# A change to a kernel

A Trainium2 kernel in raw Bass. Each change is traced through the code before it is run; then its result is given, and at the end why.

## The inputs

From the reference program:

~~~python
D_MODEL = 1024
BATCH = 1
SEQ = 512
DEPTH = 2
DEC_BATCH = 8
DEC_SEQ = 16
PAST_LEN = 512
CHUNK = 64
MIX_WIDTH = D_MODEL
RET_HEADS = 4
RET_HEAD_DIM = 64
RET_WIDTH = RET_HEADS * RET_HEAD_DIM
FOX_HEADS = 8
FOX_HEAD_DIM = 64
FOX_WIDTH = FOX_HEADS * FOX_HEAD_DIM
CONV_DIM = MIX_WIDTH - RET_WIDTH - FOX_WIDTH
CONV_W = 3
FFN_CONV_W = 3
D_FF = 256 * ((8 * D_MODEL // 3 + 255) // 256)
FOX_QBLOCK = 128
ROPE_BASE = 10000.0
NORM_EPS = 1e-6
PROJ_SIZES = (RET_WIDTH,) * 4 + (FOX_WIDTH,) * 3 + (FOX_HEADS,) + (CONV_DIM,) * 3
PROJ_DIM = sum(PROJ_SIZES)
kernel_name = "hybrid_streaming_retention_fox_conv"
_drawn_inputs = setup_inputs
def setup_inputs(seed: int = 0) -> dict:
    key = jax.random.key(seed)
    ks = jax.random.split(key, 24)
    f32 = jnp.float32
    nrm = lambda k, shape, sc: jax.random.normal(k, shape, f32) * sc
    return {
        "x_prompt": nrm(ks[0], (BATCH, SEQ, D_MODEL), 1.0),
        "x_sample": nrm(ks[1], (DEC_BATCH, DEC_SEQ, D_MODEL), 1.0),
        "cache_fox_k": nrm(ks[2], (DEPTH, DEC_BATCH, PAST_LEN, FOX_HEADS, FOX_HEAD_DIM), 1.0),
        "cache_fox_v": nrm(ks[3], (DEPTH, DEC_BATCH, PAST_LEN, FOX_HEADS, FOX_HEAD_DIM), 1.0),
        "cache_fox_logf": jax.nn.log_sigmoid(jax.random.uniform(ks[4], (DEPTH, DEC_BATCH, PAST_LEN, FOX_HEADS), f32, 1.0, 6.0)),
        "state_ret": nrm(ks[5], (DEPTH, DEC_BATCH, RET_HEADS, RET_HEAD_DIM, RET_HEAD_DIM), 0.3),
        "state_conv": nrm(ks[6], (DEPTH, DEC_BATCH, CONV_W - 1, CONV_DIM), 1.0),
        "state_ffn_conv": nrm(ks[7], (DEPTH, DEC_BATCH, FFN_CONV_W - 1, D_FF), 1.0),
        "norm_mix": 1.0 + nrm(ks[8], (DEPTH, D_MODEL), 0.02),
        "w_in": nrm(ks[9], (DEPTH, D_MODEL, PROJ_DIM), D_MODEL ** -0.5),
        "ret_gn_gain": 1.0 + nrm(ks[10], (DEPTH, RET_WIDTH), 0.02),
        "fox_q_gain": 1.0 + nrm(ks[11], (DEPTH, FOX_HEADS, FOX_HEAD_DIM), 0.02),
        "fox_k_gain": 1.0 + nrm(ks[12], (DEPTH, FOX_HEADS, FOX_HEAD_DIM), 0.02),
        "fox_f_bias": jax.random.uniform(ks[13], (DEPTH, FOX_HEADS), f32, 1.0, 6.0),
        "conv_w": nrm(ks[14], (DEPTH, CONV_W, CONV_DIM), CONV_W ** -0.5),
        "w_out": nrm(ks[15], (DEPTH, MIX_WIDTH, D_MODEL), MIX_WIDTH ** -0.5),
        "norm_ffn": 1.0 + nrm(ks[16], (DEPTH, D_MODEL), 0.02),
        "w_gate": nrm(ks[17], (DEPTH, D_MODEL, D_FF), D_MODEL ** -0.5),
        "w_up": nrm(ks[18], (DEPTH, D_MODEL, D_FF), D_MODEL ** -0.5),
        "ffn_conv_w": nrm(ks[19], (DEPTH, FFN_CONV_W, D_FF), FFN_CONV_W ** -0.5),
        "w_down": nrm(ks[20], (DEPTH, D_FF, D_MODEL), D_FF ** -0.5),
    }
def setup_inputs(seed=0):
    import zlib
    import numpy as np
    out = dict(_drawn_inputs(seed))
    spreads = {}
    factors = {'ret_gn_gain': 6.532, 'fox_q_gain': 8.0, 'fox_k_gain': 2.873}
    for name, (base, spread) in spreads.items():
        noise = np.random.default_rng([zlib.crc32(name.encode()), seed]).standard_normal(out[name].shape)
        drawn = base * np.exp(spread * noise) if base else spread * noise
        out[name] = __import__('jax').numpy.asarray(drawn.astype(out[name].dtype))
    for name, factor in factors.items():
        out[name] = (out[name] * factor).astype(out[name].dtype)
    return out
~~~

## The kernel

This version passes the check below. Parts that the changes do not touch are left out, as marked.

~~~python
from contextlib import ExitStack
import numpy as np
import concourse.bass as bass
from concourse import mybir
F32 = mybir.dt.float32
F32R = mybir.dt.float32r
BF16 = mybir.dt.bfloat16
ACT = mybir.ActivationFunctionType
ALU = mybir.AluOpType
X = mybir.AxisListType.X
P = 128
D = 1024
KT = D // P
SEQ, NB, NS, PAST = 512, 8, 16, 512
NTOK = SEQ + NB * NS
TT = NTOK // P
TP = SEQ // P
TS = TP
DEPTH = 2
RH, HD, FH = 4, 64, 8
RW, FW, CW = RH * HD, FH * HD, 256
DFF = 2816
PAIRS = DFF // 256
# ... lines 24 to 34 left out
SLOTS = 3
FL, CC, CH, CB, WO, G0 = 4, 22, 24, 26, 28, 36
C0 = 2
SLABS = G0 + 4 + 6 * (PAIRS - 1) + 2
LOOP0 = G0 + 4
DLAST = SLABS - 2
# ... lines 41 to 47 left out
NCONST = _at
# ... lines 49 to 85 left out
class Banks:
    def __init__(self, full, free):
        self.full, self.free = full, free
# ... lines 89 to 92 left out
        assert key not in self.jobs
        self.jobs[key] = (bank, self.n[bank], self.per)
        self.n[bank] += 1
    def loop(self, times, jobs):
        per = [0] * 8
        for _, bank in jobs:
            per[bank] += 1
        self.per = per
        for key, bank in jobs:
            self.job(key, bank)
        for b in range(8):
            self.n[b] += (times - 1) * per[b]
        self.per = None
    def count(self, key, l, it):
        bank, before, per = self.jobs[key]
        v = l * self.n[bank] + (before + 1)
        return v if per is None else v + it * per[bank]
    def bank(self, key):
        return self.jobs[key][0]
    def wait_room(self, eng, key, l, it=None):
        eng.wait_ge(self.free[self.bank(key)], self.count(key, l, it))
    def wait_full_before(self, eng, key, l, it=None):
        eng.wait_ge(self.full[self.bank(key)], self.count(key, l, it) - 1)
    def wait_full(self, eng, key, l, it=None):
        eng.wait_ge(self.full[self.bank(key)], self.count(key, l, it))
    def wait_taken(self, eng, key, l, it=None):
        eng.wait_ge(self.free[self.bank(key)], self.count(key, l, it) + 1)
    def wait_all_taken(self, eng, keys, l):
        last = {self.bank(key): key for key in sorted(keys, key=lambda key: self.jobs[key][1])}
        for key in last.values():
# ... lines 123 to 129 left out
def fox_units():
    return [(h, qb) for h in range(FH) for qb in range(TP)]
D_BANKS = (4, 5, 6, 7, 4, 5, 6, 7, 4, 5)
U_BANKS = (6, 7, 4, 5)
STEPS = 3
def batch_jobs(tag, ahead, now):
    jobs = []
    if ahead is not None:
        jobs += [(("kt", tag, p), p % 2) for p in range(4)]
        jobs += [(("ss", tag), 2 + ahead), (("sn", tag), 4)]
# ... lines 140 to 147 stand in the diff
        for g in range(2):
            j(("hT", 0, t, g), (2 * t + g) % 3)
# ... lines 150 to 193 left out
    for key, b in batch_jobs("pro", 0, None):
        j(key, b)
    banks.loop(STEPS, batch_jobs("b0", 1, 0) + batch_jobs("b1", 0, 1))
    for key, b in batch_jobs("p6", 1, 0) + batch_jobs("p7", None, 1):
        j(key, b)
    for n in range(2 * TT):
        j(("wo", n // TT, n % TT), n % 8)
    for t in range(TT):
        for g in range(2):
            j(("hT", 1, t, g), 4 + (2 * t + g) % 4)
    for i in range(4):
# ... lines 205 to 215 stand in the diff
def build(nc, a):
    with ExitStack() as ctx:
        sems = {}
        def sem(name):
            sems[name] = ctx.enter_context(nc.semaphore(name))
            return sems[name]
        bank = [ctx.enter_context(nc.psum_tensor(f"bank{i}", [P, 512], F32)) for i in range(8)]
        B = Banks([sem(f"full{i}") for i in range(8)], [sem(f"free{i}") for i in range(8)])
# ... lines 224 to 245 left out
        const = own("const", [P, NCONST])
# ... lines 247 to 278 left out
        (fqT, fkT, fv, guhi, gulo, gact) = region(
            [("fqT", [P, 4, NTOK], F32), ("fkT", [P, 4, NTOK], F32), ("fv", [P, TT, FW], F32)],
            [("guhi", [P, 2, NTOK], F32R), ("gulo", [P, 2, NTOK], F32R), ("gact", [P, 2, NY], F32)])
# ... lines 282 to 307 left out
        NM, RSUM, REC = 420, 452, 484
# ... lines 309 to 314 stand in the diff
        y_stored = sem("y_stored")
        pool_const = sem("pool_const")
        sel_ready = sem("sel_ready")
        raw_in = [sem(f"raw_in{i}") for i in range(SLOTS)]
# ... lines 319 to 322 left out
        gains_in = sem("gains_in")
# ... lines 324 to 329 left out
        x_done = sem("x_done")
# ... lines 331 to 360 left out
        stores = sem("stores")
# ... lines 362 to 394 left out
        STORES = 14
        HIS, CATS = 9, 2
        def wait_used(eng, n, l, it=None):
            if it is not None:
                j = n
                if j < 0:
                    assert j == -1
                    eng.wait_ge(B.full[B.bank(("d", "loop", 0, 1))], B.count(("d", "loop", 0, 1), l, it) - 1)
                elif j in (0, 4):
                    eng.wait_ge(slab_used, l * USED + it * 2 + (USED0 + 1 + j // 4))
                else:
                    key = {1: ("g", "loop", 1, 1), 2: ("d", "loop", 0, 4), 3: ("d", "loop", 1, 4)}[j]
                    B.wait_full(eng, key, l, it)
            elif n >= 0:
                if n in used_index:
                    eng.wait_ge(slab_used, l * USED + used_index[n] + 1)
                else:
                    B.wait_full(eng, final[n], l)
        def wait_k_stored(eng, t, l):
            half = t % 2
            eng.wait_ge(k_stored[half], l * (16 * ((TT + 1 - half) // 2)) + 16 * (t // 2 + 1))
        def slot(n):
            return n % SLOTS
        LPS = SLABS // SLOTS
        def wait_loaded(eng, n, l, it=None):
            v = l * (16 * LPS) + 16 * (n // SLOTS + 1)
            eng.wait_ge(raw_in[slot(n)], v if it is None else v + it * 32)
# ... lines 422 to 427 left out
        def apart(eng):
            eng.sem_inc(parted, 1)
        block = ctx.enter_context(nc.Block())
        def load_x(eng, t):
            src = a["x_prompt"][0, t * P:(t + 1) * P, :] if t < TP else a["x_sample"].rearrange("b s d -> (b s) d")
            eng.dma_start(x[:, t, :], src).then_inc(x_in[t], 16)
# ... lines 434 to 441 stand in the diff
                sp.wait_ge(lo_split, nth(n, l, it, 1))
                apart(sp)
                dst = raw[:, slot(n), 0:width(n)].rearrange("p (k n) -> p k n", k=src.shape[1])
                sp.dma_start(dst, src).then_inc(raw_in[slot(n)], 16)
            def slab_src(n, l):
                w = a["w_in"]
                if n in (FL, FL + 1):
                    return w_tile(w, l, 4 * (n - FL), 4, COL_FL, FH)
                if n < CC:
                    c, i = divmod(n if n < FL else n - C0, 4)
                    return w_tile(w, l, 2 * i, 2, 512 * c, 512)
                if n < WO:
                    c, i = divmod(n - CC, 2)
                    return w_tile(w, l, 4 * i, 4, COL_CONV + CW * (1, 2, 0)[c], CW)
                if n < G0:
                    c, i = divmod(n - WO, 4)
                    return w_tile(a["w_out"], l, 2 * i, 2, 512 * c, 512)
                w, i = (a["w_gate"], n - G0) if n < G0 + 2 else (a["w_up"], n - G0 - 2)
                return w_tile(w, l, 4 * i, 4, 0, 256)
# ... lines 461 to 463 left out
            def down_src(l, it, c):
                v = a["w_down"][bass.ds(l, 1), bass.ds(it * 256, 256) if it is not None else
                                slice((PAIRS - 1) * 256, DFF), :]
# ... lines 467 to 472 left out
            def load_v(l, b, u):
                sp.dma_start(vb[:, u], vview[bass.ds(l * NB + b, 1)].rearrange("o p k n -> p (o k) n"))\
# ... lines 475 to 484 stand in the diff
                sp.dma_start(rows[0:16, 0:CW], one("state_conv").rearrange("o b w c -> (o b w) c")).then_inc(rows_in, 16)
                sp.dma_start(rows[0:16, CW:], one("state_ffn_conv").rearrange("o b w c -> (o b w) c")).then_inc(rows_in, 16)
                sp.dma_start(rows[16:19, 0:CW], one("conv_w").rearrange("o w c -> (o w) c")).then_inc(rows_in, 16)
                sp.dma_start(rows[16:19, CW:], one("ffn_conv_w").rearrange("o w c -> (o w) c")).then_inc(rows_in, 16)
# ... lines 489 to 494 stand in the diff
                    for par in range(2):
# ... lines 496 to 504 stand in the diff
                    sp.dma_start(a["p_ret"][bass.ds(l, 1)].rearrange("o b h d e -> (o b h d) e")
                                 [P * hp:P * hp + P, :], pst[:, hp, :]).then_inc(stores, 16)
                sp.wait_ge(s_new, l + 1)
                for hp in range(2):
                    for par in range(2):
                        sp.dma_start(a["s_ret"][bass.ds(l, 1)].rearrange("o b h d e -> h d (o b) e")[2 * hp + par],
                                     s0[64 * par:64 * par + 64, hp, :].rearrange("d (b e) -> d b e", b=NB))\
                            .then_inc(stores, 16)
# ... lines 513 to 522 left out
                sp.dma_start(a["p_fox_logf"][bass.ds(l, 1)].rearrange("o b (t p) h -> p (o b t) h", p=P),
                             lf[:, 0:TP, :]).then_inc(stores, 16)
                sp.dma_start(a["s_fox_logf"][bass.ds(l, 1)].rearrange("o b s h -> (o b s) h"),
                             lf[:, TS, :]).then_inc(stores, 16)
                for t in range(TT):
                    sp.wait_ge(fn_ready, l * (2 * TT) + TT + t + 1)
                    if t < TP:
                        dst = a["p_fox_k"][bass.ds(l, 1)].rearrange("o b s h d -> (o b s) (h d)")[t * P:(t + 1) * P, :]
                    else:
                        dst = a["s_fox_k"][bass.ds(l, 1)].rearrange("o b s h d -> (o b s) (h d)")
                    sp.dma_start(dst, n2[:, t % 2, :]).then_inc(k_stored[t % 2], 16)
# ... lines 534 to 536 left out
                sp.dma_start(a["p_fox_v"][bass.ds(l, 1)].rearrange("o b (t p) h d -> p (o b t) (h d)", p=P),
                             fv[:, 0:TP, :]).then_inc(stores, 16)
                sp.dma_start(a["s_fox_v"][bass.ds(l, 1)].rearrange("o b s h d -> (o b s) (h d)"),
                             fv[:, TS, :]).then_inc(stores, 16)
# ... lines 541 to 543 left out
                sp.wait_ge(stores, l * (16 * STORES) + 16 * 10)
# ... lines 545 to 556 left out
                sp.dma_start(gains[:, :], one("norm_ffn").to_broadcast([P, D])).then_inc(gains_in, 16)
                for n in range(31, LOOP0):
                    load(n, l, slab_src(n, l))
                with sp.Fori(0, PAIRS - 1) as it:
                    for j in range(6):
                        src = (up_src(a["w_gate"], l, it, j) if j < 2 else down_src(l, it, j - 2) if j < 4
                               else up_src(a["w_up"], l, it, j - 4))
# ... lines 564 to 573 stand in the diff
                sp.wait_ge(gu_ready, l * PAIRS + PAIRS)
                apart(sp)
# ... lines 576 to 593 stand in the diff
                pool.sem_inc(B.free[b], 1)
            pool.sem_inc(lo_split, SLOTS)
            pool.sem_inc(x_done, 2 * TT)
            pool.memset(mhalf[:, :], -0.5)
            pool.memset(lfx[:, :, :], 0.0)
# ... lines 599 to 605 stand in the diff
                pool.tensor_tensor(col(rs, n), col(var, n), mhalf[:, 0:n], ALU.pow).then_inc(done, 1)
            def norm(which, l):
                for t in range(TT):
# ... lines 609 to 616 stand in the diff
                for t in range(TT):
                    pool.wait_ge(rot_ready, l * TT + t + 1)
# ... lines 619 to 658 left out
                def queries(b, u):
                    for par in range(2):
                        dst = qbd[64 * par:64 * par + 64, u, :].rearrange("p (c s) -> p c s", c=4)[:, :, 16 * par:16 * par + 16]
# ... lines 662 to 671 left out
                B.wait_taken(pool, ("fs", FH - 1, TP - 1), l)
# ... lines 673 to 701 left out
                pool.wait_ge(gconv, l * (2 * PAIRS) + 2)
                apart(pool)
                ffn_last(2)
                with pool.Fori(0, PAIRS - 1) as it:
                    ffn_pads(it * 2 + 4)
                    pool.wait_ge(gconv, l * (2 * PAIRS) + it * 2 + 4)
                    apart(pool)
                    ffn_last(it * 2 + 4)
        @block.scalar
        def _(act):
            split_to = [0]
            def split(n, l, it=None):
                wait_loaded(act, n, l, it)
# ... lines 715 to 721 stand in the diff
                wait_used(act, j - SLOTS, l, it)
                split(LOOP0 + j, l, it)
            def norm(which, l, splits):
                for t in range(TT + 1):
                    if t < TT:
                        act.wait_ge(x_in[t], 16)
                        act.wait_ge(x_done, l * (2 * TT) + (which * TT + TT + t + 1))
                        if t >= 2:
                            B.wait_full(act, ("hT", which, t - 2, 1), l)
                        act.activation(xn[:, t % 2, :], x[:, t, :], ACT.Square, accum_out=col(SS + t)).then_inc(sumsq, 1)
                    if t > 0:
                        for g in range(2):
                            B.wait_full(act, ("hT", which, t - 1, g), l)
                            act.activation(hhi[:, 4 * g:4 * g + 4, (t - 1) * P:t * P],
                                           bank[B.bank(("hT", which, t - 1, g))][:, :].rearrange("p (k n) -> p k n", k=4),
                                           ACT.Copy).then_inc(h_hi, 1)
                    if t in splits:
                        upto(splits[t], l)
            act.wait_ge(x_in[0], 16)
            for t in range(2, TT):
# ... lines 742 to 748 stand in the diff
                    src = bank[B.bank(key)][:, :] if view is None else view(bank[B.bank(key)])
# ... lines 750 to 756 stand in the diff
                for half in range(2):
                    evac(("fl", half), flr[:, half * HALF:(half + 1) * HALF], l, view=lambda b: b[0:FH, 0:HALF])
                upto(C0 + 6, l)
                def turned(name, dst, n, l):
                    for t in range(TT):
                        evac((name, t), dst[:, :, t * P:(t + 1) * P], l, view=quad)
                        if t in (1, 3):
                            upto(n + t - 1, l)
                turned("rt", rT, C0 + 7, l)
                for t in range(TT):
# ... lines 767 to 769 left out
                    act.activation(rv[:, t, :], bk[:, 0:256], ACT.Copy).then_inc(B.free[B.bank(("c", 1, t))], 1)
# ... lines 771 to 815 left out
                for n in range(NU + 3):
                    if n < NU:
# ... lines 818 to 826 left out
                        act.activation(pf[:, n % 3, 0:N], bank[B.bank(key)][:, 0:N], ACT.Exp, bias=col(NM + n),
                                       accum_out=col(RSUM + n)).then_inc(B.free[B.bank(key)], 1)
# ... lines 829 to 844 left out
                def step(tag, ahead, now, nb, it=None):
# ... lines 846 to 850 left out
                    if ahead is not None:
                        act.wait_ge(smax, nb)
                        o = SB + 8 * ahead
                        for key, c0, n_, acc in ((("ss", tag), 0, 512, 3), (("sn", tag), 512, P, 4)):
                            act.activation(ps[:, ahead, c0:c0 + n_], bank[B.bank(key)][:, 0:n_], ACT.Exp, bias=col(o + 2),
                                           accum_out=col(o + acc)).then_inc(B.free[B.bank(key)], 1)
                step("pro", 0, None, l * NB + 1)
                with act.Fori(0, STEPS) as it:
                    step("b0", 1, 0, l * NB + it * 2 + 2, it)
                    step("b1", 0, 1, l * NB + it * 2 + 3, it)
                step("p6", 1, 0, l * NB + NB)
# ... lines 862 to 869 stand in the diff
                        key = ("g", tag, ft, half)
# ... lines 871 to 878 left out
                        ins.then_inc(B.free[B.bank(key)], 1)
# ... lines 880 to 887 left out
                with act.Fori(0, PAIRS - 1) as it:
                    split_loop(2, l, it)
                    B.wait_room(act, ("d", "loop", 0, 1), l, it)
                    act.activation(guhi[:, :, :], gu[:, :, :], ACT.Copy).then_inc(gu_hi, 1)
                    split_loop(3, l, it)
                    act.wait_ge(glast, l * PAIRS + it + 1)
                    gate("loop", it)
                    split_loop(4, l, it)
                    silu(l * (2 * PAIRS) + it * 2 + 2, [0])
                    split_loop(5, l, it)
                    silu(l * (2 * PAIRS) + it * 2 + 2, [1])
                    for j in (6, 7):
                        split_loop(j, l, it)
                B.wait_room(act, ("d", "end", 0, 1), l)
                act.activation(guhi[:, :, :], gu[:, :, :], ACT.Copy).then_inc(gu_hi, 1)
                for g in range(6):
# ... lines 904 to 910 stand in the diff
            def split(n, l, it=None):
                dve.wait_ge(hi_split, nth(n, l, it))
                s_, w_ = slot(n), width(n)
                dve.tensor_tensor(wlo[:, s_, 0:w_], raw[:, s_, 0:w_], whi[:, s_, 0:w_].bitcast(F32),
                                  ALU.subtract).then_inc(lo_split, 1)
            def upto(n, l):
                while split_to[0] <= n:
                    split(split_to[0], l)
                    split_to[0] += 1
            def lo(out, full_, hi):
                return dve.tensor_tensor(out, full_, hi.bitcast(F32), ALU.subtract)
            def norm(which, l, splits, before=lambda t: None):
                for t in range(TT + 1):
                    before(t)
                    if t < TT:
                        if t == 0:
                            dve.wait_ge(gains_in, l * 32 + 16 * (which + 1))
                        dve.wait_ge(rstd, l * (2 * TT) + which * TT + t + 1)
                        dve.scalar_tensor_tensor(out=xn[:, t % 2, :], in0=x[:, t, :], scalar=col(RS + t), in1=gains[:, :],
                                                 op0=ALU.mult, op1=ALU.mult).then_inc(xn_ready, 1)
                    if t > 0:
                        for g in range(2):
                            key = ("hT", which, t - 1, g)
                            dve.wait_ge(h_hi, l * (4 * TT) + which * (2 * TT) + 2 * (t - 1) + g + 1)
                            lo(hlo[:, 4 * g:4 * g + 4, (t - 1) * P:t * P],
                               bank[B.bank(key)][:, :].rearrange("p (k n) -> p k n", k=4),
                               hhi[:, 4 * g:4 * g + 4, (t - 1) * P:t * P]).then_inc(B.free[B.bank(key)], 1)
                    if t in splits:
# ... lines 939 to 954 stand in the diff
                    dve.drain()
# ... lines 956 to 965 left out
                    dve.tensor_tensor(tb[:, :, 1, :], xh[:, :, 0, :], sin.to_broadcast([P, 8, 32]),
                                      ALU.mult).then_inc(B.free[B.bank(key)], 1)
# ... lines 968 to 974 left out
                    dve.tensor_tensor(nv[:, :, 1, :], tav[:, :, 1, :], tb[:, :, 1, :], ALU.add).then_inc(rot_ready, 1)
# ... lines 976 to 982 left out
                dve.tensor_tensor(lf[:, :, :], bank[B.bank("flT")][:, 0:40].rearrange("p (t h) -> p t h", t=TT),
                                  fbias[:, :].unsqueeze(1).to_broadcast([P, TT, FH]), ALU.add).then_inc(B.free[B.bank("flT")], 1)
                for n, (h, jb) in enumerate(ret_units()):
# ... lines 986 to 988 left out
                    dve.tensor_tensor(ptr[:, n % 3, 0:N], bank[B.bank(key)][:, 0:N], decp[:, h, 0:N],
                                      ALU.mult).then_inc(B.free[B.bank(key)], 1)
                dve.tensor_tensor(qw[:, :, :], rT[:, 0:2, SEQ:], K("qdec").rearrange("p (c n) -> p c n", c=2),
                                  ALU.mult).then_inc(qw_ready, 1)
                for par in range(2):
                    key = f"rss{par}"
                    B.wait_full(dve, key, l)
                    dve.tensor_tensor(ptr[:, 1, :].rearrange("p (c r n) -> p c r n", c=2, r=2)[:, :, par, :],
                                      bank[B.bank(key)][:, 0:2 * P].rearrange("p (c n) -> p c n", c=2),
                                      decs[:, :, :].rearrange("p (c r) n -> p c r n", r=2)[:, :, par, :],
                                      ALU.mult).then_inc(B.free[B.bank(key)], 1)
# ... lines 1000 to 1009 left out
                for hp in range(2):
                    key = f"rds{hp}"
                    dve.scalar_tensor_tensor(out=s0[:, hp, :], in0=s0[:, hp, :], scalar=K("g16")[:, hp:hp + 1],
                                             in1=bank[B.bank(key)][:, :], op0=ALU.mult,
                                             op1=ALU.add).then_inc(B.free[B.bank(key)], 1)
# ... lines 1015 to 1024 left out
                for key, g0, n in srcs:
                    dve.tensor_tensor(gnd[:, g0:g0 + n, :], group(key, n),
                                      col(GM + g0, n).unsqueeze(2).to_broadcast([P, n, HD]),
                                      ALU.subtract).then_inc(B.free[B.bank(key)], 1)
# ... lines 1029 to 1031 left out
                dve.tensor_reduce(col(GV, 20), gnsq[:, :, :], X, ALU.add).then_inc(gn_v, 1)
# ... lines 1033 to 1039 left out
                for c in (2, 3):
# ... lines 1041 to 1044 left out
                    for t in range(TT + 1):
                        if t < TT:
                            dve.wait_ge(fsq, l * (2 * TT) + i * TT + t + 1)
                            dve.tensor_reduce(col(FSS[i] + 8 * t, 8), heads(tA[:, t % 2, :]), X, ALU.add).then_inc(fss, 1)
                        if t > 0:
                            s_ = t - 1
                            key = ("c", c, s_)
                            dve.drain()
                            dve.wait_ge(frs, l * (2 * TT) + i * TT + s_ + 1)
                            dve.tensor_tensor(heads(n1[:, :]), heads(bank[B.bank(key)][:, :]),
                                              col(FRS[i] + 8 * s_, 8).unsqueeze(2).to_broadcast([P, FH, HD]),
                                              ALU.mult).then_inc(B.free[B.bank(key)], 1)
                            dve.drain()
                            if s_ >= 2:
                                B.wait_full(dve, ("qT" if c == 2 else "kT", s_ - 2), l)
                                if c == 3:
                                    wait_k_stored(dve, s_ - 2, l)
# ... lines 1062 to 1066 left out
                            dve.tensor_tensor(n2[:, s_ % 2, :], n1[:, :], gain[:, :], ALU.mult).then_inc(fn_ready, 1)
# ... lines 1068 to 1146 left out
                for i in range(4):
# ... lines 1148 to 1150 left out
                    mul_bank(in_padded(upad), key, plain(ccs)).then_inc(B.free[B.bank(key)], 1)
# ... lines 1152 to 1157 left out
                for i in range(4):
                    key = ("cb_", i // 2, i % 2)
                    B.wait_full(dve, key, l)
                    mul_bank(plain(oc), key, conv_out(ycv)).then_inc(B.free[B.bank(key)], 1)
                units = fox_units()
                NU = len(units)
                for n in range(NU + 4):
# ... lines 1165 to 1182 left out
                    if n >= 4:
                        h, qb = units[n - 4]
                        if h % 2 and qb == TP - 1:
                            key = ("fo", h // 2)
                            dve.wait_ge(cat_hi, l * HIS + 2 + h // 2)
                            lo(hlo[:, 2 + h // 2, 0:SEQ], bank[B.bank(key)][:, :],
                               hhi[:, 2 + h // 2, 0:SEQ]).then_inc(B.free[B.bank(key)], 1)
                for g in range(3):
# ... lines 1191 to 1193 left out
                    lo(hlo[:, 0:2, 256 * g:256 * g + w_], bank[B.bank(key)][:, :].rearrange("p (r c) -> p r c", r=2)[:, :, 0:w_],
                       hhi[:, 0:2, 256 * g:256 * g + w_]).then_inc(B.free[B.bank(key)], 1)
                def step(tag, ahead, now, b, it=None):
                    if ahead is not None:
                        for p_ in (1, 3):
                            key = ("kt", tag, p_)
                            B.wait_full(dve, key, l, it)
                            dve.tensor_copy(kT[:, p_, :], bank[B.bank(key)][:, :]).then_inc(B.free[B.bank(key)], 1)
                    if now is not None:
                        key = ("pt", tag, 1)
                        B.wait_full(dve, key, l, it)
                        dve.tensor_copy(pTs[:, now, 512:640], bank[B.bank(key)][:, 0:P]).then_inc(B.free[B.bank(key)], 1)
# ... lines 1206 to 1219 left out
                    if now is not None:
# ... lines 1221 to 1226 left out
                        ins.then_inc(B.free[B.bank(key)], 1)
# ... lines 1228 to 1235 left out
                lo(hlo[:, 2:6, SEQ:], os_[:, :, :], hhi[:, 2:6, SEQ:]).then_inc(cat_lo, 1)
                def add(key, c, t, it=None):
# ... lines 1238 to 1254 stand in the diff
                        dve.drain()
                        for i in range(4):
                            B.wait_taken(dve, ("g", tag, i // 2, i % 2), l, it)
                        dve.wait_ge(gpad_hist, l * PAIRS + 1 if it is None else l * PAIRS + it + 2)
                    conv(gact, gpad, ft, lambda j: ftap[:, ft, j:j + 1]).then_inc(gconv, 1)
                def product(wait, done):
                    dve.drain()
                    dve.wait_ge(gsilu, done)
                    for i in range(4):
                        wait(i)
                        mul_bank(plain(gu), ("u", "pro", i // 2, i % 2), conv_out(gact)).then_inc(B.free[U_BANKS[i]], 1)
# ... lines 1266 to 1269 left out
                with dve.Fori(0, PAIRS - 1) as it:
                    product(lambda i: B.wait_full_before(dve, ("d", "loop", 0, U_BANKS[i] - 4), l, it),
                            l * (2 * PAIRS) + it * 2 + 2)
                    split(LOOP0 + 2, l, it)
                    dve.wait_ge(gu_hi, l * PAIRS + it + 1)
                    lo(gulo[:, :, :], gu[:, :, :], guhi[:, :, :]).then_inc(gu_ready, 1)
                    split(LOOP0 + 3, l, it)
                    gate_conv("loop", 0, it)
                    split(LOOP0 + 4, l, it)
                    for n in range(2 * TT):
                        add(("d", "loop", n // TT, n % TT), n // TT, n % TT, it)
                        if n == 4:
                            split(LOOP0 + 5, l, it)
                    dve.drain()
                    gate_conv("loop", 1, it)
                    split(LOOP0 + 6, l, it)
                    split(LOOP0 + 7, l, it)
                product(lambda i: B.wait_full_before(dve, ("d", "end", 0, U_BANKS[i] - 4), l),
# ... lines 1288 to 1297 stand in the diff
            identb = maskb[:, 0:P]
# ... lines 1299 to 1306 left out
            def ready(n, l, it=None):
                pe.wait_ge(lo_split, nth(n, l, it, SLOTS + 1))
            def wait_h(which, l, t):
                for g in range(2):
                    B.wait_taken(pe, ("hT", which, t, g), l)
            def tm_slab(n, i, last_, acts, nk, kbase, keys, l, it=None, tiles=range(TT)):
                ready(n, l, it)
                s_ = slot(n)
                hi, lo_ = acts
                for t in tiles:
                    out = bank[B.bank(keys[t])][:, :]
                    if i == 0:
                        B.wait_room(pe, keys[t], l, it)
                    for k in range(nk):
                        ts = slice(t * P, t * P + P)
                        ins = mm3(out, hi[:, kbase + k, ts], lo_[:, kbase + k, ts], whi[:, s_, 512 * k:512 * k + 512],
                                  wlo[:, s_, 512 * k:512 * k + 512], i == 0 and k == 0, last_ and k == nk - 1)
                    if last_:
                        fill(ins, keys[t])
                if not last_ and t == TT - 1:
                    ins.then_inc(slab_used, 1)
            def fm_job(n0, keys, l, it=None, parts=(0, 1)):
                for i in parts:
                    ready(n0 + i, l, it)
                    s_ = slot(n0 + i)
# ... lines 1332 to 1352 left out
            def norm(which, l, after):
                for t in range(TT):
                    pe.wait_ge(xn_ready, l * (2 * TT) + which * TT + t + 1)
                    for g in range(2):
                        key = ("hT", which, t, g)
                        bk = bank[B.bank(key)]
                        transposes(key, [(bk[:, k * P:k * P + P], xn[:, t % 2, (4 * g + k) * P:(4 * g + k + 1) * P])
                                         for k in range(4)], l)
                    after(t)
            def turn(name, src, t, l):
# ... lines 1363 to 1368 stand in the diff
                for i, tiles in ((0, range(3)), (1, range(3)), (0, range(3, TT)), (1, range(3, TT)), (2, range(TT)), (3, range(TT))):
                    tm_slab(C0 + 4 * c + i, i, i == 3, (hhi, hlo), 2, 2 * i, [("c", c, t) for t in range(TT)], l, tiles=tiles)
                    if TS in tiles:
# ... lines 1372 to 1386 stand in the diff
                    chunk0(i, l)
# ... lines 1388 to 1390 left out
                for i in range(2):
                    ready(FL + i, l)
                    s_ = slot(FL + i)
# ... lines 1394 to 1600 left out
                def out_slab(n, l, tiles=range(TT)):
                    c, i = divmod(n, 4)
                    tm_slab(WO + n, i, i == 3, (hhi, hlo), 2, 2 * i, [("wo", c, t) for t in range(TT)], l, tiles=tiles)
                pe.wait_ge(cat_lo, l * CATS + 1)
                B.wait_all_taken(pe, [("fo", p_) for p_ in range(4)] + [("orT", g) for g in range(3)], l)
                for n in range(SLOTS - 1):
                    out_slab(n, l, range(TP))
                step("p7", None, 1, NB - 1)
                out_slab(SLOTS - 1, l, range(TP))
# ... lines 1610 to 1620 stand in the diff
                    if t >= TP - 1:
                        gate_part(t - (TP - 1), 0)
                norm(1, l, first_half)
                for t in (TP - 1, TS):
# ... lines 1625 to 1627 left out
                fm_job(G0 + 2, [("u", "pro", i // 2, i % 2) for i in range(4)], l)
                def down(first, tag, it=None):
                    for c in range(2):
                        tm_slab(first + c, 0, True, (guhi, gulo), 2, 0, [("d", tag, c, t) for t in range(TT)], l, it)
                with pe.Fori(0, PAIRS - 1) as it:
                    fm_job(LOOP0, [("g", "loop", i // 2, i % 2) for i in range(4)], l, it)
                    pe.wait_ge(gu_ready, l * PAIRS + it + 1)
                    down(LOOP0 + 2, "loop", it)
                    fm_job(LOOP0 + 4, [("u", "loop", i // 2, i % 2) for i in range(4)], l, it)
                pe.wait_ge(glast, l * PAIRS + PAIRS)
                for g in range(6):
# ... lines 1639 to 1645 stand in the diff
OUTS = (("y_prompt", (1, SEQ, D)), ("y_sample", (NB, NS, D)),
        ("p_fox_k", (DEPTH, 1, SEQ, FH, HD)), ("p_fox_v", (DEPTH, 1, SEQ, FH, HD)), ("p_fox_logf", (DEPTH, 1, SEQ, FH)),
        ("p_ret", (DEPTH, 1, RH, HD, HD)), ("p_conv", (DEPTH, 1, 2, CW)), ("p_ffn", (DEPTH, 1, 2, DFF)),
        ("s_fox_k", (DEPTH, NB, NS, FH, HD)), ("s_fox_v", (DEPTH, NB, NS, FH, HD)), ("s_fox_logf", (DEPTH, NB, NS, FH)),
        ("s_ret", (DEPTH, NB, RH, HD, HD)), ("s_conv", (DEPTH, NB, 2, CW)), ("s_ffn", (DEPTH, NB, 2, DFF)))
def kernel(**inputs):
# ... lines 1652 to 1655 left out
    c_tables, c_decay, c_masks = tables()
    arrays = {name: np.ascontiguousarray(inputs[name]) for name in INS}
    arrays.update(c_tables=c_tables, c_decay=c_decay, c_masks=c_masks.astype(ml_dtypes.bfloat16))
# ... lines 1659 to 1666 left out
~~~

## The check

Each version is built for the chip and then run in the instruction-level simulator with its race detector on. The run must end, and the outputs must be finite and agree with the reference within bounds. A version can fail by a data race, a semaphore race, a deadlock, NaN or inf, wrong values, a read of memory that it has not written, or a refusal by the build. The simulator fills memory that was never written with NaN and refuses most reads of bytes that still belong to an earlier tile. The race detector takes semaphore waits and drains, with what follows from them, as order. Queue order serves between TensorE's matmuls and transposes, except in the row-tile case below; on another engine it does not order a compute instruction's write after an earlier compute instruction's read, whatever the distance. It also counts as data races, when nothing orders them, two engines on one PSUM bank and 32-partition quadrant, reads included; two matmuls from different row tiles of one tiling mode into one bank and quadrant; and two Pool instructions in which different Q7 cores both read or both write the same 16 partitions, the cores being counted from each operand's start partition. A wait on an engine's compute instruction covers its earlier compute instructions. Most reads of SBUF or PSUM bytes last written under another tensor's name are refused, padding included.

## Change 1, to the kernel above

~~~diff
--- before.py
+++ after.py
@@ -140,8 +140,10 @@
     if now is not None:
         jobs += [(("pt", tag, 0), 6), (("pt", tag, 1), 7), (("so", tag), 5)]
     return jobs
-def down_jobs(tag):
-    return [(("d", tag, nc, t), D_BANKS[5 * nc + t]) for nc in range(2) for t in range(TT)]
+def down_jobs():
+    return [(("d", "loop", nc, t), D_BANKS[5 * nc + t]) for nc in range(2) for t in range(TT)]
+def end_jobs():
+    return [(("d", "end", nc, t), 3 + (2 * t + nc) % 5) for t in range(TT) for nc in range(2)]
 def plan_banks(banks):
     j = banks.job
     for t in range(TT):
@@ -205,11 +207,11 @@
         j(("g", "pro", i // 2, i % 2), i)
     for i in range(4):
         j(("u", "pro", i // 2, i % 2), U_BANKS[i])
-    banks.loop(PAIRS - 1, [(("g", "loop", i // 2, i % 2), i) for i in range(4)] + down_jobs("loop")
+    banks.loop(PAIRS - 1, [(("g", "loop", i // 2, i % 2), i) for i in range(4)] + down_jobs()
                + [(("u", "loop", i // 2, i % 2), U_BANKS[i]) for i in range(4)])
     for g in range(6):
         j(("last", g), g % 4)
-    for key, b in down_jobs("end"):
+    for key, b in end_jobs():
         j(key, b)
 def token_pieces(half):
     return [(0, HALF, 0)] if half == 0 else [(0, SEQ - HALF, HALF), (SEQ - HALF, HALF, None)]
@@ -309,6 +311,7 @@
         SB = 516
         def col(c, n=1, rows_=P):
             return small[0:rows_, c:c + n]
+        ident_in = sem("ident_in")
         consts_in = sem("consts_in")
         masks_in = sem("masks_in")
         x_in = [sem(f"x_in{t}") for t in range(TT)]
@@ -434,8 +437,7 @@
         @block.sync
         def _(sp):
             load_x(sp, 0)
-            sp.dma_start(const[:, :], a["c_tables"]).then_inc(consts_in, 16)
-            load_x(sp, 1)
+            sp.dma_start(const[:, 0:P], a["c_tables"][:, 0:P]).then_inc(ident_in, 16)
             def w_tile(w, l, k, nk, c, n):
                 return w[bass.ds(l, 1)].rearrange("o (k p) n -> p (o k) n", p=P)[:, k:k + nk, c:c + n]
             def load(n, l, src, it=None):
@@ -475,10 +477,13 @@
                     .then_inc(v_in[u], 16)
             def first_loads(l, layer):
                 sp.dma_start(gains[:, :], a["norm_mix"][bass.ds(layer, 1)].to_broadcast([P, D])).then_inc(gains_in, 16)
+                if l == 0:
+                    load_x(sp, 1)
                 for n in range(SLOTS):
                     load(n, l, slab_src(n, layer))
             first_loads(0, 0)
-            with sp.Fori(0, DEPTH) as l:
+            sp.dma_start(const[:, P:], a["c_tables"][:, P:]).then_inc(consts_in, 16)
+            for l in range(DEPTH):
                 def one(name):
                     return a[name][bass.ds(l, 1)]
                 sp.dma_start(fbias[:, :], one("fox_f_bias").to_broadcast([P, FH])).then_inc(foxg_in, 16)
@@ -489,6 +494,8 @@
                 sp.dma_start(fqg[:, :], one("fox_q_gain").rearrange("o h d -> o (h d)").to_broadcast([P, FW])).then_inc(foxg_in, 16)
                 sp.dma_start(fkg[:, :], one("fox_k_gain").rearrange("o h d -> o (h d)").to_broadcast([P, FW])).then_inc(foxg_in, 16)
                 sp.dma_start(gng[:, :], one("ret_gn_gain").to_broadcast([P, RW])).then_inc(foxg_in, 16)
+                for n in range(3, 6):
+                    load(n, l, slab_src(n, l))
                 sp.dma_start(decp[:, :, :], a["c_decay"][:, 0:RH * SEQ]).then_inc(dec_in, 16)
                 sp.dma_start(decs[:, :, :], a["c_decay"][:, RH * SEQ:]).then_inc(dec_in, 16)
                 for hp in range(2):
@@ -496,9 +503,7 @@
                         sp.dma_start(s0[64 * par:64 * par + 64, hp, :].rearrange("d (b e) -> d b e", b=NB),
                                      one("state_ret").rearrange("o b h d e -> h d (o b) e")[2 * hp + par])\
                             .then_inc(s0_in, 16)
-                for n in range(3, 10):
-                    load(n, l, slab_src(n, l))
-                for n in range(10, 14):
+                for n in range(6, 14):
                     load(n, l, slab_src(n, l))
                 B.wait_taken(sp, "rst", l)
                 for hp in range(2):
@@ -564,10 +569,10 @@
                         load(LOOP0 + j, l, src, it)
                 for c in range(2):
                     load(DLAST + c, l, down_src(l, None, c))
-                assert DEPTH == 2
-                B.wait_full(sp, ("g", "loop", 1, 1), l, PAIRS - 2)
-                apart(sp)
-                first_loads(l + 1, DEPTH - 1 - l)
+                if l + 1 < DEPTH:
+                    B.wait_full(sp, ("g", "loop", 1, 1), l, PAIRS - 2)
+                    apart(sp)
+                    first_loads(l + 1, l + 1)
                 for g in range(2, 6):
                     B.wait_taken(sp, ("last", g), l)
                     apart(sp)
@@ -576,18 +581,19 @@
                 for k_, (p_, s_), c0, c1 in ((0, ("p_conv", "s_conv"), 0, CW), (1, ("p_ffn", "s_ffn"), CW, CW + DFF)):
                     sp.dma_start(a[p_][bass.ds(l, 1)].rearrange("o b w c -> (o b w) c"), lrows[0:2, c0:c1]).then_inc(stores, 16)
                     sp.dma_start(a[s_][bass.ds(l, 1)].rearrange("o b w c -> (o b w) c"), lrows[2:18, c0:c1]).then_inc(stores, 16)
-                sp.wait_ge(stores, l * (16 * STORES) + 16 * STORES)
-                wait_k_stored(sp, TT - 2, l)
-                wait_k_stored(sp, TT - 1, l)
-                apart(sp)
-            sp.wait_ge(x_done, 2 * TT * (DEPTH + 1))
-            for t in range(TP):
-                sp.dma_start(a["y_prompt"][0, t * P:(t + 1) * P, :], x[:, t, :]).then_inc(y_stored, 16)
-            sp.dma_start(a["y_sample"].rearrange("b s d -> (b s) d"), x[:, TS, :]).then_inc(y_stored, 16)
+                if l + 1 < DEPTH:
+                    sp.wait_ge(stores, l * (16 * STORES) + 16 * STORES)
+                    wait_k_stored(sp, TT - 2, l)
+                    wait_k_stored(sp, TT - 1, l)
+                    apart(sp)
+            for t in range(TT):
+                sp.wait_ge(x_done, 2 * TT * DEPTH + TT + t + 1)
+                dst = a["y_prompt"][0, t * P:(t + 1) * P, :] if t < TP else a["y_sample"].rearrange("b s d -> (b s) d")
+                sp.dma_start(dst, x[:, t, :]).then_inc(y_stored, 16)
+            sp.wait_ge(stores, DEPTH * 16 * STORES)
+            wait_k_stored(sp, TT - 2, DEPTH - 1)
+            wait_k_stored(sp, TT - 1, DEPTH - 1)
             sp.wait_ge(y_stored, 16 * TT)
-            sp.wait_ge(gains_in, 16 * (2 * DEPTH + 1))
-            for s_ in range(SLOTS):
-                sp.wait_ge(raw_in[s_], 16 * (LPS * DEPTH + 1))
         @block.gpsimd
         def _(pool):
             for b in range(8):
@@ -599,7 +605,6 @@
             pool.memset(ncp[:, :].bitcast(F32), 0.0)
             pool.memset(small[:, :], 0.0)
             pool.drain().then_inc(pool_const, 1)
-            pool.wait_ge(consts_in, 16)
             def rsqrt(ss, var, rs, n, scale, done):
                 pool.tensor_scalar(col(var, n), col(ss, n), scale, EPS, ALU.mult, ALU.add)
                 pool.drain()
@@ -609,8 +614,9 @@
                     pool.wait_ge(sumsq, l * (2 * TT) + which * TT + t + 1)
                     apart(pool)
                     rsqrt(SS + t, VAR + t, RS + t, 1, 1.0 / D, rstd)
-            with pool.Fori(0, DEPTH) as l:
+            for l in range(DEPTH):
                 norm(0, l)
+                pool.wait_ge(consts_in, 16)
                 pool.wait_ge(foxg_in, l * 64 + 64)
                 apart(pool)
                 pool.tensor_scalar(fqg[:, :], fqg[:, :], HD ** -0.5, None, ALU.mult)
@@ -715,7 +721,12 @@
                 act.activation(whi[:, slot(n), 0:width(n)], raw[:, slot(n), 0:width(n)], ACT.Copy).then_inc(hi_split, 1)
             def upto(n, l):
                 while split_to[0] <= n:
-                    wait_used(act, split_to[0] - SLOTS, l)
+                    if split_to[0] >= SLOTS or l == 0:
+                        wait_used(act, split_to[0] - SLOTS, l)
+                    elif split_to[0] == 0:
+                        B.wait_full(act, ("u", "loop", 1, 1), l - 1, PAIRS - 2)
+                    else:
+                        B.wait_full(act, ("d", "end", split_to[0] - 1, TT - 1), l - 1)
                     split(split_to[0], l)
                     split_to[0] += 1
             def split_loop(j, l, it):
@@ -742,7 +753,7 @@
                 load_x(act, t)
             act.dma_start(maskb[:, :], a["c_masks"]).then_inc(masks_in, 16)
             act.wait_ge(pool_const, 1)
-            with act.Fori(0, DEPTH) as l:
+            for l in range(DEPTH):
                 split_to[0] = 0
                 def evac(key, out, l, it=None, view=None):
                     B.wait_full(act, key, l, it)
@@ -750,7 +761,7 @@
                     act.activation(out, src, ACT.Copy).then_inc(B.free[B.bank(key)], 1)
                 def quad(b):
                     return b[:, :].rearrange("p (c n) -> p c n", c=4)
-                norm(0, l, {0: 1, 1: 2})
+                norm(0, l, {0: 1, 1: 2} if l == 0 else {0: 0, 2: 1, 3: 2})
                 upto(FL + 1, l)
                 evac("taps", taps[:, :, :], l, view=lambda b: b[:, 0:NCT * NTAP].rearrange("p (c n) -> p c n", c=NCT))
                 upto(C0 + 4, l)
@@ -862,8 +873,8 @@
                 step("p7", None, 1, None)
                 B.wait_taken(act, ("so", "p7"), l)
                 act.activation(hhi[:, 2:6, SEQ:], os_[:, :, :], ACT.Copy).then_inc(cat_hi, 1)
-                upto(G0 + 1, l)
-                norm(1, l, {1: G0 + 2})
+                upto(G0 - 1, l)
+                norm(1, l, {0: G0, 2: G0 + 1, 3: G0 + 2})
                 def gate(tag, it=None):
                     for i in range(4):
                         ft, half = i // 2, i % 2
@@ -904,7 +915,6 @@
                     B.wait_full(act, ("last", g), l)
                     act.activation(lrows[:, g * 512:(g + 1) * 512], bank[B.bank(("last", g))][0:NLAST, :],
                                    ACT.Copy).then_inc(B.free[B.bank(("last", g))], 1)
-                B.wait_full(act, ("d", "end", 1, 4), l)
         @block.vector
         def _(dve):
             split_to = [0]
@@ -939,16 +949,30 @@
                         upto(splits[t], l)
             def heads(ap, n=FH):
                 return ap.rearrange("p (h d) -> p h d", h=n)
-            dve.wait_ge(consts_in, 16)
+            def add_last(t, l):
+                for c in range(2):
+                    key = ("d", "end", c, t)
+                    B.wait_full(dve, key, l)
+                    dve.tensor_tensor(x[:, t, 512 * c:512 * c + 512], x[:, t, 512 * c:512 * c + 512],
+                                      bank[B.bank(key)][:, :], ALU.add).then_inc(B.free[B.bank(key)], 1)
+                dve.drain().then_inc(x_done, 1)
+            dve.wait_ge(ident_in, 16)
             dve.wait_ge(pool_const, 1)
             ident = K("ident")
             dve.tensor_tensor(small[:, 536:544], ident[:, 0:8], ident[:, 32:40], ALU.add)
             dve.drain()
             dve.tensor_copy(sel[:, :, :], small[:, 536:544].unsqueeze(2).to_broadcast([P, FH, P])).then_inc(sel_ready, 1)
-            with dve.Fori(0, DEPTH) as l:
+            for l in range(DEPTH):
                 split_to[0] = 0
-                norm(0, l, {0: 1, 1: 2})
+                def complete_last(t):
+                    for t_ in (0, 1) if t == 0 else range(t + 1, min(t + 2, TT)):
+                        add_last(t_, l - 1)
+                if l == 0:
+                    norm(0, l, {0: 1, 1: 2})
+                else:
+                    norm(0, l, {0: 0, 2: 1, 3: 2}, complete_last)
                 upto(C0 + 5, l)
+                dve.wait_ge(consts_in, 16)
                 cs = K("cs").rearrange("p (t s d) -> p t s d", t=TT, s=2)
                 for t in range(TT):
                     key = ("c", 0, t)
@@ -1238,17 +1262,17 @@
                     B.wait_full(dve, key, l, it)
                     dve.tensor_tensor(x[:, t, 512 * c:512 * c + 512], x[:, t, 512 * c:512 * c + 512],
                                       bank[B.bank(key)][:, :], ALU.add).then_inc(B.free[B.bank(key)], 1)
-                for c in range(2):
-                    upto(WO + 4 * c + 5, l)
-                    for t in range(TT if c == 0 else 0):
-                        add(("wo", c, t), c, t)
-                        if t == 1:
-                            upto(WO + 6, l)
+                upto(WO + 5, l)
+                for t in range(TT):
+                    add(("wo", 0, t), 0, t)
+                    if t == 1:
+                        upto(WO + 6, l)
+                upto(WO + 7, l)
                 def complete(t):
                     for t_ in (0, 1) if t == 0 else range(t + 1, min(t + 2, TT)):
                         add(("wo", 1, t_), 1, t_)
                         dve.drain().then_inc(x_done, 1)
-                norm(1, l, {1: G0 + 2}, complete)
+                norm(1, l, {0: G0, 2: G0 + 1, 3: G0 + 2}, complete)
                 upto(G0 + 3, l)
                 def gate_conv(tag, ft, it=None):
                     if ft == 0:
@@ -1288,10 +1312,9 @@
                         l * (2 * PAIRS) + 2 * PAIRS)
                 dve.wait_ge(gu_hi, l * PAIRS + PAIRS)
                 lo(gulo[:, :, :], gu[:, :, :], guhi[:, :, :]).then_inc(gu_ready, 1)
-                for n in range(2 * TT):
-                    add(("d", "end", n // TT, n % TT), n // TT, n % TT)
-                    if n >= TT:
-                        dve.drain().then_inc(x_done, 1)
+                if l + 1 == DEPTH:
+                    for t in range(TT):
+                        add_last(t, l)
         @block.tensor
         def _(pe):
             ident = K("ident")
@@ -1363,6 +1386,9 @@
                 key = (name, t)
                 bk = bank[B.bank(key)]
                 transposes(key, [(bk[:, k * P:k * P + P], src[:, k * P:k * P + P]) for k in range(4)], l)
+            def down_end(t, l):
+                for c in range(2):
+                    tm_slab(DLAST + c, 0, True, (guhi, gulo), 2, 0, [("d", "end", c, t_) for t_ in range(TT)], l, tiles=[t])
             def chunk0(i, l, tiles=range(TT)):
                 tm_slab(i, i, i == 3, (hhi, hlo), 2, 2 * i, [("c", 0, t) for t in range(TT)], l, tiles=tiles)
             def chunk(c, l, name, ready_):
@@ -1372,15 +1398,17 @@
                         for t in TURNS.get(i, ()):
                             ready_(t)
                             turn(name, n2[:, t % 2, :], t, l)
-            pe.wait_ge(consts_in, 16)
+            pe.wait_ge(ident_in, 16)
             pe.wait_ge(pool_const, 1)
             pe.wait_ge(sel_ready, 1)
-            with pe.Fori(0, DEPTH) as l:
+            for l in range(DEPTH):
                 def first_slabs(t):
-                    if t > 0:
-                        wait_h(0, l, t - 1)
+                    if l > 0 and t < 2:
+                        down_end(3 + t, l - 1)
+                    for t_ in () if t == 0 or (l > 0 and t == 1) else (0, 1) if l > 0 and t == 2 else (t - 1,):
+                        wait_h(0, l, t_)
                         for i in range(2):
-                            chunk0(i, l, [t - 1])
+                            chunk0(i, l, [t_])
                 norm(0, l, first_slabs)
                 first_slabs(TT)
                 for i in (2, 3):
@@ -1610,11 +1638,18 @@
                 pe.wait_ge(cat_lo, l * CATS + CATS)
                 for n in range(SLOTS):
                     out_slab(n, l, [TS])
-                for n in range(SLOTS, 8):
+                for n in range(SLOTS, 6):
                     out_slab(n, l)
+                def out_end(t):
+                    for n in (6, 7):
+                        out_slab(n, l, [t])
+                for t in range(3):
+                    out_end(t)
                 def gate_part(i, half):
                     fm_job(G0, [("g", "pro", ft, half) for ft in range(2)], l, parts=(i,))
                 def first_half(t):
+                    if t < 2:
+                        out_end(3 + t)
                     if t == TP - 1:
                         for t_ in range(TP - 1):
                             wait_h(1, l, t_)
@@ -1639,7 +1674,8 @@
                     bk = bank[B.bank(("last", g))]
                     transposes(("last", g), [(bk[0:NLAST, k * P:(k + 1) * P], last[:, 4 * g + k, :]) for k in range(4)], l)
                 pe.wait_ge(gu_ready, l * PAIRS + PAIRS)
-                down(DLAST, "end")
+                for t in range(TT if l + 1 == DEPTH else 3):
+                    down_end(t, l)
 INS = ("x_prompt", "x_sample", "cache_fox_k", "cache_fox_v", "cache_fox_logf", "state_ret", "state_conv",
        "state_ffn_conv", "norm_mix", "w_in", "ret_gn_gain", "fox_q_gain", "fox_k_gain", "fox_f_bias", "conv_w",
        "w_out", "norm_ffn", "w_gate", "w_up", "ffn_conv_w", "w_down")
~~~

### Trace

1. The diff, in order.
- `down_jobs` now plans only "loop"; `end_jobs` puts ("d","end",nc,t) in bank 3 + (2t+nc)%5, with t outermost.
- `ident_in` is new. The constants load as `const[:, 0:P]` and `const[:, P:]`, and `load_x(sp, 1)` moves into `first_loads`.
- The layer loops become Python loops. SP loads slabs 3 to 5 before the decay and `s0` loads.
- The next-layer `first_loads` and the store waits become conditional, and y is stored per tile on `x_done`.
- Pool and DVE wait on `consts_in` later; PE waits on `ident_in`.
- ACT's `upto` waits on named jobs for the first three slabs of layer 1, and the norm splits are spread out. ACT's final ("d","end",1,4) wait goes.
- DVE defers the last down adds into the next norm as `add_last`.
- PE gains `down_end` and `out_end`, interleaved with the norms.

2. The end plan, run out. Indices (nc,t): (0,0) bank 3, (1,0) bank 4, (0,1) bank 5, (1,1) bank 6, (0,2) bank 7, (1,2) bank 3, (0,3) bank 4, (1,3) bank 5, (0,4) bank 6, (1,4) bank 7. Each of banks 3 to 7 holds two end jobs. The old plan had ("d","end",0,t) in banks 4, 5, 6, 7, 4. Two unchanged lines name end keys as stand-ins for banks: ACT's `B.wait_room(act, ("d", "end", 0, 1), l)` and DVE's `("d", "end", 0, U_BANKS[i] - 4)`.

3. Does ACT's stand-in still mean the same? ("d","end",0,1) was in bank 5 and is still there, first among that bank's end jobs. Its predecessor is ("u","loop",1,1), since `U_BANKS[3]` is 5 and the "last" jobs use banks 0 to 3. Room means that DVE took the last up product, so `gu` is complete before `guhi` is written. This closes.

4. DVE's final product runs `for i in range(4): wait(i)` with `wait_full_before`, that is full[bank] >= count - 1: every earlier job in the key's bank must be full. The intent is that the up job in bank `U_BANKS[i]` is full. By hand:
- i=0: U bank 6, key ("d","end",0,2), now bank 7. It is first there, so the wait asks for up job 1, a later PE fill than up job 0. The order suffices.
- i=1: U bank 7, key ("d","end",0,3), now bank 4. Before it in bank 4 stands ("d","end",1,0), which `end_jobs` emits second.
- i=2: U bank 4, key ("d","end",0,0), now bank 3, preceded by ("last",3).
- i=3: U bank 5, key ("d","end",0,1), bank 5, preceded by up job 3.

5. Does i=1 really require the fill of ("d","end",1,0)? `job` stores `self.n[bank]` before incrementing it. If bank 4's count is N before the end jobs, ("d","end",1,0) gets before = N and ("d","end",0,3) gets N+1. In layer 0 `count` gives N+2, since `self.per` is None outside the loop, and `wait_full_before` asks for full[4] >= N+1. The Nth fill is the last loop up job in bank 4; fill N+1 is the end job ("d","end",1,0). The old key ("d","end",0,3) was first in bank 7, where count - 1 was exactly the up job's fill.

6. Who makes that fill, and when? On PE, `tm_slab(DLAST + 1, 0, True, ...)` ends with `fill(ins, keys[t])`, called from `down_end(0, l)`. Before it stands `pe.wait_ge(gu_ready, l * PAIRS + PAIRS)`, value 11 in layer 0. The loop gives ten increments of `gu_ready`, one per trip; the eleventh comes from `lo(gulo[:, :, :], gu[:, :, :], guhi[:, :, :]).then_inc(gu_ready, 1)`, which stands after the final `product` on the same DVE queue.

7. Could another increment of full[4] satisfy it? The "last" jobs fill banks 0 to 3 only, and the next layer's jobs come later on PE. The loop's bank-4 fills are the counted N. DVE therefore waits for PE's end fill, PE waits for `gu_ready` 11, and that needs DVE past `product`. ACT's `guhi` write also waits for product i=3, so nothing outside breaks the cycle. DVE stands at i=1 on every schedule, in layer 0.

8. Does anything fail before that point? Constants: DVE's first read is `ident[:, 0:8]` and `ident[:, 32:40]` after `ident_in`. Whether "ident" is the first 128 columns is in the left-out layout; the split at P is consistent with it. DVE waits on `consts_in` before `K("cs")`, and pool before its gain work. Closes as far as printed.

9. `out_end` in layer 0: ("wo",1,t) has banks 5, 6, 7, 0, 1 by n%8. hT 1 of tile 0 needs banks 4 and 5; `complete(0)` takes tiles 0 and 1 first. Tile 1 needs 6 and 7; `complete(1)` takes tile 2 from bank 7. `out_end(3)` and `out_end(4)` use banks 0 and 1, whose earlier "wo" jobs DVE takes in `add(("wo", 0, t), 0, t)`. Slab WO+6 = 34 is in slot 1, as is G0+1 = 37, split at t = 2. Its `slab_used` increment comes with t == TT - 1 in `out_end(4)`, issued after tile 1's transposes. No cycle here.

10. SP's earlier loads of slabs 3 to 5 wait on `lo_split` for slabs 0 to 2, all split inside norm 0, so nothing depends on the delayed `s0` load. For y, SP waits to 20 + 5 + t + 1; ten initial plus twenty increments give 30 at t = 4. Closes.

11. Layer 1's spread: slot 1 of slab 100 is released by ("d","end",0,4) and slot 2 of slab 101 by ("d","end",1,4), both filled in `down_end(4)` after tile 1's transposes; DVE's `complete_last(0)` and `complete_last(1)` free banks 4 to 7 first. This would hold, but it lies beyond step 7.

12. Weighing: the replanned end banks leave DVE's final `product` waiting on a count that includes an end job depending on that product. It is certain, in layer 0, and no earlier fault appears in the printed lines. The forecast is a hang.

Verdict before the run: it deadlocks (chance of passing: 3 in 100).

### Result

The version deadlocked.

~~~text
DeadlockException: Deadlock detected!
simulate(): machine quiescent with 36 timeline(s) still parked — deadlock:
  core 0 I-1079: parked on SemWait { wait: SyncWait { sync_type: semaphore, id: 143, ant_name: Some("sumsq"), wait_mode: sem_ge_imm, wait_value: Some(11), wait_reg: None }, receive_overhead_ns: 8 }
  core 0 I-2038: parked on SemWait { wait: SyncWait { sync_type: semaphore, id: 113, ant_name: Some("free5"), wait_mode: sem_ge_imm, wait_value: Some(75), wait_reg: None }, receive_overhead_ns: 8 }
  core 0 I-3654: parked on SemWait { wait: SyncWait { sync_type: semaphore, id: 104, ant_name: Some("full4"), wait_mode: sem_ge_imm, wait_value: Some(72), wait_reg: None }, receive_overhead_ns: 7 }
[cut]
~~~

## Trying a fix

Step 5 found it: `full4` at 72 is the i=1 wait of DVE's final `product`. `free5` at 75 is ACT's `wait_room` for that product, and `sumsq` 11 is Pool already in layer 1. The repair must await the up jobs themselves, keeping `end_jobs`.

~~~diff
--- before.py
+++ after.py
@@ -1309,5 +1309,5 @@
                     split(LOOP0 + 6, l, it)
                     split(LOOP0 + 7, l, it)
-                product(lambda i: B.wait_full_before(dve, ("d", "end", 0, U_BANKS[i] - 4), l),
+                product(lambda i: B.wait_full(dve, ("u", "loop", i // 2, i % 2), l, PAIRS - 2),
                         l * (2 * PAIRS) + 2 * PAIRS)
                 dve.wait_ge(gu_hi, l * PAIRS + PAIRS)
~~~

Each wait now names the last trip's up job in the bank that `product` reads, whatever the end plan is, so `gu_ready` 11 no longer depends on an end fill. Loop keys keep their trip count, and later fills in those banks come after `gu_ready`. ACT's stand-in in bank 5 still holds. The risk is a fault in layer 1, where deferred adds, down tiles and first slabs interleave; by hand these close, but left-out banks and tensor aliases are unseen. Chance of passing: 85 in 100.

The patched version passed the check.

The run confirms that the patch cures the fault; the patched version was not run on a chip. Each wait now ends at the fill that `product` reads, so no order is added and no part of the change or overlap is given up. The totals 72 for `full4` and 75 for `free5` rest on left-out jobs, so they cannot be recounted here. The cycle itself stands in the printed lines, and the patch changes only DVE's final `product` waits. ACT's `wait_room` and the loop's `wait_full_before` still borrow down keys and could name up jobs.

## Why change 1 failed

The deciding rule is the code's own count: `wait_full_before` asks for every job planned in the key's bank ahead of that key, whichever job the waiting engine means. Before the change, `D_BANKS` put the first four end keys first among the end jobs in banks 4 to 7, so each borrowed key stood directly behind its up job. A chip would hang too: the Trainium skill's page on debugging hangs lists unsatisfiable semaphore waits as a cause.

The trace in hindsight. The forecast was right. Steps 4 to 6 decided it: the moved key, the count of N+1, and the fill behind `gu_ready` 11. Step 3's reading of ACT's wait as sound is borne out, since the patched version leaves that line alone and passes. Step 8 rested on the left-out position of "ident"; the patched version keeps the split at P and passes. The closings in steps 9 to 11 hold in the same run, since the patch leaves their lines as they were.

To carry over. When a bank plan is reordered, look up every wait that borrows a job's key to name a bank, whether or not that job moved, and recount which job now precedes it there; a "full before" wait then may ask for a fill that depends on the waiter.
